# A change to a kernel

A Trainium2 kernel in raw Bass. Each change is traced through the code before it is run; then its result is given, and at the end why.

## The inputs

From the reference program:

~~~python
D_MODEL = 1024
BATCH = 1
SEQ = 1024
DEPTH = 2
DEC_BATCH = 8
DEC_SEQ = 1
PAST_LEN = 4096
PAGE_SIZE = 128
HEAD_DIM = 64
ROT_DIM = HEAD_DIM // 4
ROPE_THETA = 500000.0
DILATED_GROUPS = ((128, 1), (512, 4), (2048, 16))
N_GROUPS_A = len(DILATED_GROUPS)
N_HEADS_A = D_MODEL // HEAD_DIM
N_HEADS_B = D_MODEL // HEAD_DIM
N_KV_HEADS_B = 2
GQA_B = N_HEADS_B // N_KV_HEADS_B
WINDOW_B = 128
BLOCK_B = 128
D_FF = 2816
CONV_W = 3
N_MIXERS = 2
N_LAYERS_A = (DEPTH + 1) // 2
N_LAYERS_B = DEPTH // 2
ALPHA = (2.0 * DEPTH) ** 0.25
BETA = (8.0 * DEPTH) ** -0.25
LN_EPS = 1e-5
NEG_INF = -1e30
SCALE = 1.0 / math.sqrt(HEAD_DIM)
kernel_name = "hybrid_dilated_swa_sink_convffn_step"
~~~

The reference program's inputs, by name, type and shape:

~~~text
x_prompt: float32 [1, 1024, 1024]
x_sample: float32 [8, 1, 1024]
cache_a1: float32 [1, 8, 2, 128, 16, 64]
cache_a2: float32 [1, 8, 2, 512, 16, 64]
cache_a3: float32 [1, 8, 2, 2048, 16, 64]
cache_b: float32 [1, 8, 2, 128, 2, 64]
state_ffn: float32 [2, 8, 2, 2816]
w_qkv_a: float32 [1, 1024, 9216]
w_o_a: float32 [1, 1024, 1024]
w_qkv_b: float32 [1, 1024, 1280]
b_qkv_b: float32 [1, 1280]
sinks_b: float32 [1, 16]
w_o_b: float32 [1, 1024, 1024]
b_o_b: float32 [1, 1024]
w_up: float32 [2, 1024, 5632]
conv_w: float32 [2, 3, 2816]
conv_b: float32 [2, 2816]
w_down: float32 [2, 2816, 1024]
ln_g: float32 [2, 2, 1024]
ln_b: float32 [2, 2, 1024]
~~~

## The kernel

This version passes the check below. Parts that the changes do not touch are left out, as marked.

~~~python
import math
from contextlib import ExitStack
import numpy as np
import concourse.bass as bass
from concourse import mybir
F32 = mybir.dt.float32
F32R = mybir.dt.float32r
ALU = mybir.AluOpType
ACT = mybir.ActivationFunctionType
AX_X = mybir.AxisListType.X
P = 128
D = 1024
SEQ = 1024
NS = 8
T = SEQ + NS
PAST = 4096
HD = 64
NH = D // HD
ROT = HD // 4
THETA = 500000.0
GROUPS = ((128, 1), (512, 4), (2048, 16))
NG = len(GROUPS)
DIL = [d for _, d in GROUPS]
NKV_B = 2
# ... lines 25 to 28 left out
SCALE = 1.0 / math.sqrt(HD)
BIG = 1e30
KT = D // P
PAIRS = NH // 2
QT = SEQ // P
# ... lines 34 to 36 left out
CW = 352
KEYS = 128
def f32(ap):
    return ap.bitcast(F32)
def need(eng, sem, count):
    if isinstance(count, int) and count <= 0:
        return
    eng.wait_ge(sem, count)
# ... lines 45 to 48 left out
def semaphore(nc, name, sems):
    sems.append(nc.alloc_semaphore(name))
# ... lines 51 to 83 left out
SUPER = QT // 2
# ... lines 85 to 95 left out
def mixer_a(nc, x_hi, x_lo, dram, s_roll):
    ctx = ExitStack()
    sems = []
    with ctx:
        def sb(name, shape, dt=F32):
            return ctx.enter_context(nc.sbuf_tensor("a_" + name, shape, dt))
        def ps(name):
            return ctx.enter_context(nc.psum_tensor("a_" + name, [P, 512], F32))
        def sem(name):
            return semaphore(nc, "a_" + name, sems)
        raw = sb("raw", [P, 2, KT, P])
        v = sb("v", [P, QT, P])
        vt = sb("vt", [P, T])
        cos = sb("cos", [P, T])
        sin = sb("sin", [P, T])
        mask = sb("mask", [P, 2 * P])
        mask3 = sb("mask3", [P, P])
        ident = sb("ident", [P, P])
        ev = sb("ev", [P, 2, CW])
        rot = sb("rot", [P, CW])
        qp = sb("qp", [P, 2, CW])
# ... lines 117 to 127 left out
        qs, ks = (sb(name, [P, NG, PAIRS, NS]) for name in ("qs", "ks"))
# ... lines 129 to 131 left out
        with ExitStack() as lent:
            def sb_lent(name, shape, dt=F32R):
                return lent.enter_context(nc.sbuf_tensor("a_" + name, shape, dt))
# ... lines 135 to 141 stand in the diff
        pv_bank = ps("pv")
        x_bank = ps("vT_factors")
        s_const, s_xhi, s_xlo, s_sel, s_zero = (sem(x) for x in ("const", "xhi", "xlo", "selr", "zero"))
        x_in = [sem(f"x_in{i}") for i in range(KT)]
        w_in = [sem("w_in0"), sem("w_in1")]
        s_whi, s_wlo, s_gemm, s_evac = (sem(x) for x in ("whi", "wlo", "gemm", "evac"))
        s_shuf, s_t1, s_t2, s_qp, s_kq = (sem(x) for x in ("shuf", "t1", "t2", "qp", "kq"))
        kq_out = [sem("kq_out0"), sem("kq_out1")]
        s_vout, s_vtr, s_vev = (sem(x) for x in ("vout", "vtr", "vev"))
        s_scores, s_masked, s_probs, s_ptr, s_pt, s_pv, s_oev = (
            sem(x) for x in ("scores", "masked", "probs", "ptr", "pt", "pv", "oev"))
# ... lines 153 to 197 stand in the diff
        def steps(body):
            for u in range(-SUPER, NU + 2):
                body(u, u // SUPER, u % SUPER)
        def attends(u):
            return 0 <= u < NU
        def projects(i):
            return i + 1 < NI
        def pair_group(i):
            return divmod(i, NG)
        def merged(i, s):
            q, g = pair_group(i)
            if not 0 <= i < NI or q == 0 or g == 0 or s < 2:
                return None
            return q, 4 * (g - 1) + 2 * (s - 2)
# ... lines 212 to 217 stand in the diff
        def send_stats(queue, q):
            need(queue, s_stcp, q)
            need(queue, s_f, q - 1)
            queue.dma_start(dram["st_scr"], stT[:, :]).then_inc(s_stout, 16)
        def fetch_stats(queue, q, arrived, *which):
            need(queue, s_stout, q * 16)
            for w in which:
                src = dram["st_scr"][w * 48:(w + 1) * 48, :].rearrange("(g h j) i -> g (h j i)", g=NG, h=2)
                queue.dma_start(sr[:, w, 0, :], src[0].rearrange("(r i) -> r i", i=P)).then_inc(arrived, 16)
                for h in range(2):
                    row = src[1, h * SEQ:(h + 1) * SEQ].rearrange("(c b j i) -> b j c i", c=4, b=2, i=32)
                    for b in range(2):
                        queue.dma_start(
                            sr[8 * h + 4 * b:8 * h + 4 * b + 4, w, 1, :].rearrange("j (c i) -> j c i", c=4),
                            row[b]).then_inc(arrived, 16)
# ... lines 233 to 235 left out
        def store_merged(queue, p, tiles=slice(0, QT)):
            cols = slice(tiles.start * P, tiles.stop * P)
# ... lines 238 to 242 left out
        def _(sp_e):
            def load_block(b):
                need(sp_e, s_wlo, b - 1)
                sp_e.dma_start(raw[:, b % 2], dram["w_a"][b].rearrange("p (k c) -> p k c", k=KT)).then_inc(w_in[b % 2], 16)
# ... lines 247 to 253 left out
            for dst, name in ((cos, "cos"), (sin, "sin"), (mask, "mask_a"), (mask3, "mask_c"), (ident, "ident")):
                sp_e.dma_start(dst[:, :], dram[name]).then_inc(s_const, 16)
            sp_e.dma_start(vt[0:HD, 0:QT * P], dram["sel"]).then_inc(s_const, 16)
            load_block(2)
            pieces = [piece for it in range(4) for piece in roll_pieces(dram, it)]
# ... lines 259 to 286 stand in the diff
                if r < 3:
                    need(sp_e, s_qp, 6 * i1 + r + 1)
                    sp_e.dma_start(dram["kT"][g1][q1 * P:(q1 + 1) * P, off:off + width], qp[:, r % 2, 0:width]
                                   ).then_inc(kq_out[r % 2], 16)
            def body(u, i, s):
                q, g = pair_group(i)
                if attends(u):
                    roll(u)
                    if s == 0:
                        need(sp_e, s_evac, 9 * (i + 1))
# ... lines 297 to 323 stand in the diff
            sp_e.dma_start(dram["o_scr"].rearrange("(m p) s -> p m s", p=P)[:, :, SEQ:T], ot).then_inc(s_oout, 16)
            sp_e.wait_ge(s_oout, 16 * (PAIRS + 2))
            sp_e.wait_ge(s_vout, 16 * NI)
            sp_e.wait_ge(kq_out[0], 32 * NI)
            sp_e.wait_ge(kq_out[1], 16 * NI)
        @block.scalar
        def _(act):
            def split_w(b):
                act.wait_ge(w_in[b % 2], 16 * (b // 2 + 1))
                need(act, s_gemm, 3 * (b - 1))
                act.copy(w_hi[:, b % 2], raw[:, b % 2]).then_inc(s_whi, 1)
            split_w(0)
            for i in range(KT):
                act.wait_ge(x_in[i], 16)
                act.copy(x_hi[:, i, :], o[:, (i % 6) // NG, i % NG, :]).then_inc(s_xhi, 1)
# ... lines 339 to 346 left out
            def weigh(q):
                need(act, s_dd, q)
                act.activation(mw[:, :, :], dd[:, :, :], ACT.Exp).then_inc(s_mw, 1)
            def exponentials(u):
                i, s = divmod(u, SUPER)
                q, g = pair_group(i)
                for j in range(2):
                    w0 = first_key(u, j)
                    for h in range(2):
                        c = g * 16 + h * 8 + 2 * s + j
                        need(act, s_masked, 4 * u + 2 * j + h + 1)
                        act.activation(sp[:, u % 2, j, h, w0:], sp[:, u % 2, j, h, w0:], ACT.Exp,
                                       bias=st[:, q % 2, c:c + 1], scale=-1.0,
                                       accum_out=st[:, q % 2, 48 + c:49 + c]).then_inc(s_probs, 1)
            def evacuate_o(u):
# ... lines 362 to 367 stand in the diff
                act.copy(pair_tokens(o[:, q % 2, g, 0:SEQ], g, s), pair_shape(src, g)).then_inc(s_oev, 1)
            def turned_probs(u):
                need(act, s_pv, 2 * u)
                for j in range(2):
                    c0 = 2 * first_key(u, j)
                    need(act, s_ptr, 2 * u + j + 1)
                    act.copy(pt[:, j, c0:], pt_bank[j][:, c0:]).then_inc(s_pt, 1)
            def evacuate_v(u, i, s):
                need(act, s_vtr, 2 * i + s + 1)
                need(act, s_pv, 2 * (u - 1))
                act.copy(v[:, 4 * s:4 * s + 4, :].rearrange("p a b -> p (a b)"), x_bank[:, :]).then_inc(s_vev, 1)
# ... lines 379 to 409 left out
            def body(u, i, s):
# ... lines 411 to 427 left out
                if projects(i):
                    turned = TURNED_AT[s]
                    for k, c in enumerate(CHUNKS_AT[s]):
                        if s > 0 and k < len(turned):
                            class_turned(i + 1, turned[k])
# ... lines 433 to 448 stand in the diff
        def _(pool):
            def split_w(b):
                pool.wait_ge(s_whi, b + 1)
                pool.tensor_tensor(w_lo[:, b % 2], raw[:, b % 2], f32(w_hi[:, b % 2]), ALU.subtract).then_inc(s_wlo, 1)
            def turn(i1, r):
                g1, k = i1 % NG, 6 * i1 + r
                off, width = CHUNKS[r % 3]
                need(pool, s_evac, 9 * i1 + r + 1)
                need(pool, s_kq, k - 1)
                need(pool, kq_out[r % 2], (32, 16)[r % 2] * i1 + (0, 0, 16, 16, 32, 16)[r])
                pool.tensor_tensor(qp[:, r % 2, 0:width], ev[:, r % 2, 0:width], cos[:, off:off + width],
                                   ALU.mult).then_inc(s_t2, 1)
                need(pool, s_t1, k + 1)
# ... lines 462 to 504 stand in the diff
            pool.wait_ge(s_vout, 16 * NI)
            for g in range(NG):
                pool.dma_start(vs[:, g], dram["vT"][g].rearrange("(m p) s -> p m s", p=P)[:, :, SEQ:T]).then_inc(s_dvs, 16)
        @block.vector
        def _(dve):
# ... lines 510 to 513 left out
                                  ALU.subtract).then_inc(s_xlo, 1)
            dve.wait_ge(s_const, 16 * 6)
# ... lines 516 to 521 stand in the diff
            def plain(ap, g):
                return ap if g == 0 else ap.rearrange("r (i c) -> r i c", c=DIL[g])
            def step(q, idx, ins):
                ins.then_inc(s_dve, 1)
                need(dve, s_dve, q * 8 + (idx + 1 - 8))
            def differences(q):
                if q < PAIRS:
                    need(dve, s_srin, q * (16 * 14))
                else:
                    dve.wait_ge(s_lcp, 1)
# ... lines 532 to 537 left out
            def factors(q):
# ... lines 539 to 541 left out
                den = sr[:, 1]
# ... lines 543 to 554 left out
            def replicate_stats(w):
# ... lines 556 to 561 left out
                cols = st[:, (PAIRS - 1) % 2, 48 * w:48 * w + 48]
# ... lines 563 to 578 left out
            def mask_scores(u):
# ... lines 580 to 582 left out
                for j in range(2):
                    w0 = first_key(u, j)
                    for h in range(2):
# ... lines 586 to 588 left out
                        dve.tensor_tensor_reduce(out=sp[:, u % 2, j, h, w0:],
                                                 in0=s_bank[h][:, 2 * P * j + w0:2 * P * (j + 1)], in1=mk,
                                                 scale=1.0, scalar=3.0e38, op0=ALU.add, op1=ALU.min,
                                                 accum_out=st[:, q % 2, c:c + 1]).then_inc(s_masked, 1)
            def turn(i1, r):
# ... lines 594 to 599 left out
                dve.tensor_tensor(rot[:, 0:width], rot[:, 0:width], sin[:, off:off + width], ALU.mult).then_inc(s_t1, 1)
            def body(u, i, s):
                q, g = pair_group(i)
                i0, s0 = divmod(u - 1, SUPER)
                if merged(i0, s0):
# ... lines 605 to 612 stand in the diff
                if u == NU:
                    replicate_stats(0)
                if u == NU:
                    replicate_stats(1)
                if attends(u) and q > 0 and g == 1 and s < 2:
# ... lines 618 to 622 left out
            nd = [0]
            def ordered(ins):
# ... lines 625 to 639 stand in the diff
                ordered(dve.reciprocal(den[:, col], den[:, col]))
# ... lines 641 to 646 stand in the diff
                                                 None, ALU.mult)
                last.then_inc(s_dn, 1)
# ... lines 649 to 655 stand in the diff
                ordered(dve.tensor_tensor(ot2, ot2, pn[:, 2], ALU.add))
            def own_heads(half):
                if half == 0:
                    dve.wait_ge(s_ddiag, 16)
                dve.wait_ge(s_val, NG * (half + 1))
                for x in range(2):
                    cols = slice(512 * x, 512 * x + 512)
                    last = dve.tensor_tensor(om[half][:, cols], v_banks[half][x][:, :], diag[:, cols], ALU.mult)
# ... lines 664 to 675 stand in the diff
                    own_values()
                if j == 3:
# ... lines 678 to 680 left out
            dve.tensor_tensor(ot, pv_bank[:, 0:PAIRS * NS].rearrange("p (m s) -> p m s", m=PAIRS), ot2,
                              ALU.add).then_inc(s_dot, 1)
        @block.tensor
        def _(pe):
            def stats_transpose(q):
# ... lines 686 to 688 left out
                pe.transpose(x_bank[0:96, 0:P], st[:, (q - 1) % 2, :], ident[:, :]).then_inc(s_sttr, 1)
# ... lines 690 to 716 left out
            def scores(u):
# ... lines 718 to 723 left out
                for j in range(2):
                    t, w0 = 2 * s + j, first_key(u, j)
                    for h in range(2):
                        rows = slice(HD * h, HD * h + HD)
                        q_cols, k_cols = slice(t * P, (t + 1) * P), slice((t - 1) * P + w0, (t + 1) * P)
                        pe.matmul(s_bank[h][:, 2 * P * j + w0:2 * P * (j + 1)], kq[i % 2][rows, 1, q_cols],
                                  kq[i % 2][rows, 0, k_cols], start=True, stop=True).then_inc(s_scores, 1)
# ... lines 731 to 736 stand in the diff
                    need(pe, s_pt, 2 * u + j + 1)
                    b0 = first_key(u, j) // P
                    for b in range(b0, 2):
                        kt = 2 * s + j - 1 + b
                        for h in range(2):
                            c, rows = (2 * b + h) * P, slice(HD * h, HD * h + HD)
# ... lines 743 to 779 left out
            def body(u, i, s):
                if attends(u):
                    scores(u)
                if u == NU + 1:
# ... lines 784 to 793 stand in the diff
                    stats_transpose(stats_due(i, s))
                if merged(i, s):
                    spread_factors(*merged(i, s))
# ... lines 797 to 862 stand in the diff
                pe.wait_ge(s_dom, half + 1)
                dst = pv_bank[:, 0:PAIRS * NS].rearrange("p (m s) -> p m s", s=NS)
                for m in range(PAIRS):
                    last = pe.matmul(dst[:, m, 4 * half:4 * half + 4], om[half][:, m * P:(m + 1) * P], sel_b,
                                     start=True, stop=True)
# ... lines 868 to 881 stand in the diff
            gather_heads(0)
            for j in (4, 5):
                spread_factors(PAIRS, j)
            value_four(4)
# ... lines 886 to 894 left out
RING = 3
# ... lines 896 to 915 left out
NORM.sort(key=lambda x: x[2])
# ... lines 917 to 939 left out
def trunk(nc, x_hi, x_lo, banks, ring, zb, dram, layer):
# ... lines 941 to 945 left out
    with ctx:
        def sb(name, shape, dt=F32):
            return ctx.enter_context(nc.sbuf_tensor(f"t{layer}_" + name, shape, dt))
        def sem(name):
            return semaphore(nc, f"t{layer}_" + name, sems)
# ... lines 951 to 954 left out
        raw, w_hi, w_lo = ring
# ... lines 956 to 968 left out
        bias = sb("bias", [P, KT])
# ... lines 970 to 975 left out
        s_wlo = [sem("wlo_pool"), sem("wlo_dve")]
# ... lines 977 to 1476 left out
def mixer_b(nc, x_hi, x_lo, banks, ring, zb, dram):
    ctx = ExitStack()
    sems = []
    with ctx:
        def sb(name, shape, dt=F32):
            return ctx.enter_context(nc.sbuf_tensor("b_" + name, shape, dt))
        def sem(name):
            return semaphore(nc, "b_" + name, sems)
        raw, w_hi, w_lo = ring
        views = mixer_b_constants(zb)
        cos, sin, mask, ident, nsink, bias = (views[name] for name in ("cos", "sin", "mask", "ident", "nsink", "bias"))
# ... lines 1488 to 1492 left out
        vt = sb("vt", [P, T])
# ... lines 1494 to 1496 left out
        qp = sb("qp", [P, 2, CW])
# ... lines 1498 to 1504 left out
        den = sb("den", [P, 3, 2, 2])
        rden = sb("rden", [P, 3, 2, 2])
        qbd = sb("d_qbd", [P, NS, NKV_B, 16])
        vb = raw[:, 2, :].rearrange("p (b f) -> p b f", b=NS)
        kown = sb("d_kown", [P, NKV_B, NS])
        vs = sb("d_vs", [P, NKV_B, NS])
        probs = sb("d_probs", [P, 2, KEYS + 1])
        diag = sb("d_diag", [P, P])
        sel_h = sb("d_sel_h", [P, P])
        own = sb("d_own", [P, PAIRS, 4])
        own_x = sb("d_own_x", [P, 2, PAIRS, 4])
        dn = sb("d_dn", [P, 2, PAIRS, 4])
        pn = sb("d_pn", [P, PAIRS, NS])
# ... lines 1518 to 1522 left out
        nmx, dden, dts, des = (dsm[:, k, :] for k in range(4))
        kd = raw[:, 0:2, :].rearrange("p v (b k) -> p v b k", b=NS)
        om, pts = (sb(name, [P, 2, P])[:, :, :] for name in ("d_om", "d_pts"))
        kc = KEYS + 1
        gb = banks[6:8]
        gemm_bank = gb[0]
        s_bank, pt_bank, v_bank = banks[0:2], banks[2:4], banks[4:6]
        pv_bank = v_bank[0]
        s_prep, s_vt = sem("prep"), sem("vt")
        w_in = [sem("w_in0"), sem("w_in1")]
        s_whi, s_wlo, s_gemm, s_evac = (sem(x) for x in ("whi", "wlo", "gemm", "evac"))
        s_shuf, s_t1, s_t2, s_qp, s_rhi, s_rlo = (sem(x) for x in ("shuf", "t1", "t2", "qp", "rhi", "rlo"))
        r_out = [sem("r_out0"), sem("r_out1")]
        s_vout, s_vtr, s_vev = (sem(x) for x in ("vout", "vtr", "vev"))
# ... lines 1537 to 1541 left out
         s_dfin, s_dot) = (sem("d_" + x) for x in ("con", "k", "vs", "z", "key", "min", "exp", "es", "step", "norm", "tr", "pts",
                                                   "dn", "val", "om", "fin", "ot"))
# ... lines 1544 to 1550 left out
        TURNS = [(K0, 0), (Q0, 0), (K0, 1), (Q0, 1), (K0, 2), (Q0, 2)] + [(b, ch) for b in range(K1, NBLK) for ch in range(3)]
        HELD = (0, 2, 1, 3)
# ... lines 1553 to 1839 left out
            def ordered(ins):
                nd[0] += 1
                ins.then_inc(s_dstep, 1)
                dve.wait_ge(s_dstep, nd[0])
            def smallest():
                dve.wait_ge(s_dcon, 16 * 6)
                dve.wait_ge(s_dkey, 1)
                scores = gemm_bank[:, 0:2 * kc].rearrange("p (h c) -> p h c", h=2)[:, :, 1:]
                dve.tensor_scalar(dts, sink[:, 0:1].broadcast_to((P, 2)), -1.0, None, ALU.mult)
                ordered(dve.tensor_reduce(nmx, scores, op=ALU.min, axis=AX_X))
                ordered(dve.tensor_tensor(nmx, nmx, dts, ALU.min))
                dve.tensor_tensor(dts, nmx, sink[:, 0:1].broadcast_to((P, 2)), ALU.add).then_inc(s_dmin, 1)
            def normalise():
                dve.wait_ge(s_dexp, 2)
                dve.wait_ge(s_des, 1)
                ordered(dve.tensor_tensor(dden, dden, des, ALU.add))
                ordered(dve.reciprocal(dden, dden))
                dve.wait_ge(s_dz, 2)
                for half in range(2):
                    last = dve.tensor_scalar(probs[:, half, :], probs[:, half, :], dden[:, half:half + 1], None, ALU.mult)
                last.then_inc(s_dnorm, 1)
                dve.wait_ge(s_dnorm, 1)
                for half in range(2):
                    last = dve.tensor_scalar(dn[:, half], own[:, :, :], probs[:, half, KEYS:kc], None, ALU.mult)
                last.then_inc(s_dn, 1)
# ... lines 1865 to 1977 left out
            def key_products():
                pe.wait_ge(s_rhi, 3 * (2 + PAIRS))
                pe.wait_ge(s_evac, len(TURNS))
                pe.wait_ge(s_dk, 16 * 4)
                for half in range(2):
                    for own_key in range(2):
                        for kv in range(NKV_B):
                            for j in range(4):
                                b, c0 = 4 * half + j, half * kc + KEYS * own_key
                                rhs = kown[:, kv, b:b + 1] if own_key else kd[:, kv, b, :]
                                last = pe.matmul(gemm_bank[32 * j:32 * j + 16, c0:c0 + (1 if own_key else KEYS)],
                                                 qbd[:, b, kv, :], rhs, start=(kv == 0), stop=(kv == NKV_B - 1),
                                                 tile_position=(0, 32 * j))
                last.then_inc(s_dkey, 1)
# ... lines 1992 to 2044 left out
    for g, rows in ((2, 8), (1, 1), (0, 1), (3, 1)):
        src, dst = (dram["cache_b"], dram["roll_b"]) if g == 3 else (dram[f"cache{g}"], dram[f"roll{g}"])
# ... lines 2047 to 2060 left out
def build(nc, dram):
# ... lines 2062 to 2065 left out
    banks = [nc.alloc_psum_tensor(f"bank{i}", [P, 512], F32) for i in range(8)]
    ring = [nc.alloc_sbuf_tensor(name, [P, RING, KT * P], dt) for name, dt in (("raw", F32), ("w_hi", F32R), ("w_lo", F32R))]
# ... lines 2068 to 2073 left out
    with nc.Block() as block:
        @block.sync
        def _(sp):
            sp.wait_ge(s_roll, 16 * ROLLS)
def shape_constants():
# ... lines 2079 to 2083 left out
    cos, sin = np.ones((P, T), f), np.zeros((P, T), f)
    half = ROT // 2
# ... lines 2086 to 2091 left out
    out = dict(
        cos=cos, sin=sin, ident=np.eye(P, dtype=f),
# ... lines 2094 to 2108 left out
    own = lambda want: ((b4[:, None, None] == seqs) & want & real[:, None, None]).astype(f)
# ... lines 2110 to 2121 left out
def lay_out(x_prompt, x_sample, cache_a1, cache_a2, cache_a3, cache_b, state_ffn, w_qkv_a, w_o_a, w_qkv_b,
            b_qkv_b, sinks_b, w_o_b, b_o_b, w_up, conv_w, conv_b, w_down, ln_g, ln_b):
    ins = shape_constants()
    ins["xT"] = np.concatenate([x_prompt[0], x_sample[:, 0]], 0).T
    w = w_qkv_a[0].reshape(KT, P, NG, 3, PAIRS, P)[:, :, :, [1, 0, 2]]
    ins["w_a"] = w.transpose(4, 2, 3, 1, 0, 5).reshape(PAIRS * NG * 3, P, D)
    for g, cache in enumerate((cache_a1, cache_a2, cache_a3)):
# ... lines 2129 to 2135 stand in the diff
    twice = lambda a, kv: np.concatenate([a[..., HD * kv:HD * kv + HD]] * 2, -1)
    ins["w_b"] = weight_blocks(np.concatenate([twice(wk, 0), twice(wk, 1), wv, wq], 1))
    ins["bias_b"] = feature_tiles(np.concatenate([twice(bk, 0), twice(bk, 1), bv, bq]))
    ins["sinks"] = sinks_b[0]
    ins["sink_rows"] = np.tile(np.pad(sinks_b[0], (0, 32 - NH)), 4)[:, None]
# ... lines 2141 to 2158 left out
def kernel(**inputs):
    import concourse.bacc as bacc
    from concourse.bass_utils import run_bass_kernel_spmd
    ins = lay_out(**{k: np.asarray(v) for k, v in inputs.items()})
    nc = bacc.Bacc("TRN2", target_bir_lowering=False, num_devices=1)
    dram = {k: nc.dram_tensor(k, v.shape, F32, kind="ExternalInput").ap() for k, v in ins.items()}
    dram.update({k: nc.dram_tensor(k, s, F32, kind="ExternalOutput").ap() for k, s in OUTPUTS.items()})
    dram.update({k: nc.dram_tensor(k, s, F32, kind="Internal").ap() for k, s in SCRATCH.items()})
# ... lines 2167 to 2184 left out
~~~

## The check

Each version is built for the chip and then run in the instruction-level simulator with its race detector on. The run must end, and the outputs must be finite and agree with the reference within bounds. A version can fail by a data race, a semaphore race, a deadlock, NaN or inf, wrong values, a read of memory that it has not written, or a refusal by the build. The simulator fills memory that was never written with NaN and refuses most reads of bytes that still belong to an earlier tile.

## Change 1, to the kernel above

~~~diff
--- before.py
+++ after.py
@@ -135,7 +135,11 @@
             w_hi = sb_lent("w_hi", [P, 2, KT, P])
             w_lo = sb_lent("w_lo", [P, 2, KT, P])
             kq = [sb_lent(f"kq{i}", [P, 2, SEQ], F32) for i in range(2)]
-        units_kv = sb("units_kv", [P, 12, KT, P])
+        units_kv = sb("units_kv", [P, 13, KT, P])
+        kacc = sb("d_kacc", [P, 2, NG * (KEYS + 1)])
+        qbd = sb("d_qbd", [P, NS, 16])
+        own_qk = sb("d_own_qk", [P, NG, NS, 16])
+        head_rows = sb("d_head_rows", [P, 2])
         gb = [ps(f"gemm{i}") for i in range(2)]
         s_bank = [ps(f"scores{i}") for i in range(2)]
         pt_bank = [ps(f"probsT{i}") for i in range(2)]
@@ -153,45 +157,40 @@
         s_sttr, s_stcp, s_stout, s_srin, s_dve, s_dd, s_mw, s_f, s_fb, s_fbm, s_fbr, s_oout = (
             sem(x) for x in ("sttr", "stcp", "stout", "srin", "dve", "dd", "mw", "f", "fb", "fbm", "fbr", "oout"))
         s_rep, s_lst, s_lcp = (sem(x) for x in ("replicas", "last_stats", "last_copied"))
-        s_dcon, s_dvs, s_ddiag, s_qz, s_gz, s_qbd, s_key, s_val = (
-            sem("d_" + x) for x in ("con", "vs", "diag", "qz", "gz", "qbd", "key", "val"))
+        s_dcon, s_dvs, s_ddiag, s_qz, s_gz, s_qbd, s_key, s_val, s_kadd, s_ownk, s_own = (
+            sem("d_" + x) for x in ("con", "vs", "diag", "qz", "gz", "qbd", "key", "val", "kadd", "ownk", "own"))
         s_dmin, s_dexp, s_dstep, s_dnorm, s_dtr, s_dpts, s_dn, s_dfin, s_dpn, s_dom, s_dot = (
             sem("d_" + x) for x in ("min", "exp", "step", "norm", "tr", "pts", "dn", "fin", "pn", "om", "ot"))
-        ring = [raw[:, 0]] + [units_kv[:, k] for k in (0, 2, 4, 5, 8, 9, 1, 3, 10, 11, 6, 7)]
+        k_unit = units_kv[:, 8]
+        ring = [units_kv[:, k] for k in (9, 10, 11, 12)] + [raw[:, 0]]
+        ring += [units_kv[:, k] for k in (0, 2, 4, 5, 1, 3, 8, 6, 7)]
         RD = len(ring)
         d_in = [sem(f"d_unit{i}") for i in range(RD)]
-        qbd = [x.rearrange("p (b m c) -> p b m c", b=NS, m=KT) for x in (
-            cos[:, 0:NS * KT * 16], sin[:, 0:NS * KT * 16], raw[:, 1].rearrange("p a b -> p (a b)"))]
+        s_kin = sem("d_key_in")
         flat = ev[:, :, :].rearrange("p a b -> p (a b)")
         vs = flat[:, 0:192].rearrange("p (g m s) -> p g m s", g=NG, m=PAIRS)
         sel_h, sel_b, nmx, den = rot[:, 0:128], rot[:, 128:132], rot[:, 132:134], rot[:, 134:136]
         own = rot[:, 136:168].rearrange("p (m s) -> p m s", m=PAIRS)
         spread, one = rot[:, 168:313], rot[:, 312:313]
-        own_qk = qp[:, :, :].rearrange("p a b -> p (a b)")[:, 0:NG * NS * 16].rearrange("p (g b c) -> p g b c", g=NG, b=NS)
         only1, only2 = spread[:, 0:32], spread[:, 32:48]
         rows1 = spread[:, 48:112].rearrange("p (h b r) -> p h b r", h=2, b=2)
         rows2 = spread[:, 112:144].rearrange("p (h r) -> p h r", h=2)
         copies1 = [o[:, 0, 1 + w, 0:512].rearrange("p (b x i) -> p b x i", b=2, i=32) for w in range(2)]
         copies2 = [o[:, 0, 1 + w, 512:768].rearrange("p (x e) -> p x e", x=16) for w in range(2)]
         last_bank = x_bank, pt_bank[0]
-        probs = vt[:, 0:2 * NG * (KEYS + 1)].rearrange("p (h c) -> p h c", h=2)
+        probs = kacc[:, :, :]
         dn = vt[:, 776:968].rearrange("p (h g m s) -> p h g m s", h=2, g=NG, m=PAIRS)
         turned_sp = sp[:, :, :, :, :].rearrange("p a b c d -> p (a b c d)")
-        pts = turned_sp[:, 0:768].rearrange("p (h g r) -> p h g r", h=2, g=NG)
+        pts = vt[:, 0:768].rearrange("p (h g r) -> p h g r", h=2, g=NG)
         pn = turned_sp[:, 768:960].rearrange("p (g m s) -> p g m s", g=NG, m=PAIRS)
         ot, ot2 = (turned_sp[:, a:a + 64].rearrange("p (m s) -> p m s", m=PAIRS) for a in (960, 1024))
         om = [cos[:, 0:D], sin[:, 0:D]]
         diag = raw[:, 1].rearrange("p a b -> p (a b)")
-        key_bank, v_banks = gb, (s_bank, pt_bank)
+        v_banks = gb, s_bank
         kc = KEYS + 1
-        units = [("k", g, b) for g in range(NG) for b in range(NS)]
-        units += [("v", g, b) for half in range(2) for g in range(NG) for b in range(4 * half, 4 * half + 4)]
-        fours = len(units) // 8
-        before, slot_of, loads = [], [], []
-        for i in range(len(units)):
-            before.append(None if i < 9 or 16 <= i < 20 else i - 9 if i < 16 else i - RD)
-            slot_of.append(i if i < 9 else i - 7 if before[i] is None else slot_of[before[i]])
-            loads.append(1 if before[i] is None else loads[before[i]] + 1)
+        key_cols = pv_bank[:, 2 * P:4 * P].rearrange("p (h k) -> p h k", h=2)
+        own_cols = gb[1][:, 0:2 * NG].rearrange("p (h g) -> p h g", h=2)
+        units = [(g, b) for half in range(2) for g in range(NG) for b in range(4 * half, 4 * half + 4)]
         NI = PAIRS * NG
         NB = NI * 3
         NU = NI * SUPER
@@ -212,6 +211,11 @@
         def stats_due(i, s):
             q, g = pair_group(i)
             return q if 0 <= i < NI and q > 0 and g == 0 and s == 2 else None
+        def key_step(i):
+            return 0 if i == NI - 1 else 1
+        def keys_by(u):
+            i, s = divmod(u, SUPER)
+            return min(i + (1 if s >= key_step(i) else 0), NI)
         def first_key(u, j):
             i, s = divmod(u, SUPER)
             return (1 - blocks_before(i % NG, 2 * s + j)) * P
@@ -259,28 +263,28 @@
             def roll(u):
                 for dst, src in pieces[2 * u:2 * u + 2]:
                     sp_e.dma_start(dst, src).then_inc(s_roll, 16)
-            def load_unit(i):
-                kind, g, b = units[i]
-                slot, prior = slot_of[i], before[i]
-                if i == 0:
+            def load_key(i):
+                q, g = pair_group(i)
+                need(sp_e, s_key, i)
+                sp_e.dma_start(k_unit, dram["k_dec0"][g * PAIRS + q]).then_inc(s_kin, 16)
+            def load_value(i):
+                g, b = units[i]
+                if i >= RD:
+                    sp_e.wait_ge(s_val, (i - RD) // 4 + 1)
+                elif i == 4:
                     sp_e.wait_ge(s_wlo, NB - 1)
-                elif i < 3:
+                elif i in (5, 6):
                     sp_e.wait_ge(s_gemm, 3 * (NB - 1))
-                elif i < 7:
+                elif i in (7, 8):
                     sp_e.wait_ge(s_scores, 4 * (NU - SUPER))
-                elif i < 9:
+                elif i in (9, 10):
                     sp_e.wait_ge(s_gemm, 3 * NB)
-                elif prior is None:
+                elif i == 11:
+                    sp_e.wait_ge(s_key, NI)
+                elif i > 11:
                     sp_e.wait_ge(s_scores, 4 * NU)
-                elif prior < len(units) // 2:
-                    sp_e.wait_ge(s_key, prior // 4 + 1)
-                else:
-                    sp_e.wait_ge(s_val, prior // 4 + 1 - fours)
-                if kind == "k":
-                    sp_e.dma_start(ring[slot], dram["k_dec0"][g * NS + b]).then_inc(d_in[slot], 16)
-                else:
-                    src = dram[f"cache{g}"][b, 1].rearrange("(k s) f -> k s f", s=DIL[g])[:, 0, :]
-                    sp_e.dma_start(ring[slot], src.rearrange("k (a f) -> k a f", a=KT)).then_inc(d_in[slot], 16)
+                src = dram[f"cache{g}"][b, 1].rearrange("(k s) f -> k s f", s=DIL[g])[:, 0, :]
+                sp_e.dma_start(ring[i % RD], src.rearrange("k (a f) -> k a f", a=KT)).then_inc(d_in[i % RD], 16)
             def store_turned(i1, r):
                 q1, g1 = pair_group(i1)
                 off, width = CHUNKS[r % 3]
@@ -297,27 +301,34 @@
                         sp_e.dma_start(dram["vT"][g][q * P:(q + 1) * P, :], vt[:, :]).then_inc(s_vout, 16)
                 if s in SPLIT_AT and i + 2 < NI:
                     load_block(3 * (i + 1) + SPLIT_AT[s] + 2)
-                if u == NU - SUPER - 3:
-                    load_unit(0)
+                if attends(u + SUPER) and s == 2:
+                    load_key(i + 1)
+                if u == SUPER:
+                    for k in range(4):
+                        load_value(k)
+                if u == NU - SUPER - 1:
+                    load_value(4)
                 if projects(i):
                     for r in TURNED_AT[s]:
                         store_turned(i + 1, r)
                 if u == NU - SUPER - 1:
-                    for k in range(1, 7):
-                        load_unit(k)
+                    for k in range(5, 9):
+                        load_value(k)
                 if stats_due(i, s):
                     send_stats(sp_e, stats_due(i, s))
                     fetch_stats(sp_e, stats_due(i, s), s_srin, 0, 1)
                 if attends(u) and q >= 2 and g == 0 and s == 1:
                     store_merged(sp_e, q - 2)
             steps(body)
-            for k in range(7, len(units) // 2 + RD):
-                load_unit(k)
-            sp_e.wait_ge(s_key, fours)
+            for k in (9, 10):
+                load_value(k)
+            sp_e.wait_ge(s_wlo, NB)
             sp_e.dma_start(diag, dram["diag0"]).then_inc(s_ddiag, 16)
+            for k in range(11, RD):
+                load_value(k)
             store_merged(sp_e, PAIRS - 2)
-            for k in range(len(units) // 2 + RD, len(units)):
-                load_unit(k)
+            for k in range(RD, len(units)):
+                load_value(k)
             for layer in range(2):
                 sp_e.dma_start(dram["roll_ffn"][layer], dram["ffn_rows"][layer, :, 1, :]).then_inc(s_roll, 16)
             sp_e.wait_ge(s_dot, 1)
@@ -362,6 +373,7 @@
                 i, s = divmod(u, SUPER)
                 q, g = pair_group(i)
                 need(act, s_pv, 2 * u + 2)
+                need(act, s_key, keys_by(u + 2))
                 if g == 0 and s == 0:
                     need(act, s_oout, 16 * (q - 1))
                 src = pv_bank[:, 0:2 * P].rearrange("p (i q) -> p i q", i=2)
@@ -433,16 +445,21 @@
                         if s == 0 and k == 2:
                             class_turned(i + 1, turned[0])
                         evacuate(i + 1, c)
+                if u == NU - 2:
+                    for half in range(2):
+                        act.wait_ge(s_dmin, half + 1)
+                        act.activation(probs[:, half, :], probs[:, half, :], ACT.Exp, scale=-1.0,
+                                       bias=nmx[:, half:half + 1], accum_out=den[:, half:half + 1]).then_inc(s_dexp, 1)
+                if u in (NU - 1, NU):
+                    half = u - (NU - 1)
+                    if half == 0:
+                        act.wait_ge(s_vout, 16 * NI)
+                        act.wait_ge(s_vtr, 2 * NI)
+                    act.wait_ge(s_dtr, half + 1)
+                    act.copy(pts[:, half, :, :].rearrange("p g r -> p (g r)"), gb[half][:, 0:NG * P]).then_inc(s_dpts, 1)
             steps(body)
             copy_last_stats(1)
             weigh(PAIRS)
-            for half in range(2):
-                act.wait_ge(s_dmin, half + 1)
-                act.activation(probs[:, half, :], key_bank[half][:, 0:NG * kc], ACT.Exp, scale=-1.0,
-                               bias=nmx[:, half:half + 1], accum_out=den[:, half:half + 1]).then_inc(s_dexp, 1)
-                for g in range(NG):
-                    act.wait_ge(s_dtr, half * NG + g + 1)
-                    act.copy(pts[:, half, g, :], (pv_bank, gb[0])[(half * NG + g) % 2][:, 0:P]).then_inc(s_dpts, 1)
             for half in range(2):
                 store_merged(act, PAIRS - 1, slice(4 * half, 4 * half + 4))
         @block.gpsimd
@@ -462,43 +479,40 @@
                 need(pool, s_t2, k + 1)
                 pool.tensor_tensor(qp[:, r % 2, 0:width], rot[:, 0:width], qp[:, r % 2, 0:width],
                                    ALU.add).then_inc(s_qp, 1)
+            def sample_queries(i):
+                q, g = pair_group(i)
+                need(pool, s_kq, 6 * (i + 1))
+                need(pool, s_key, i)
+                if g == 0:
+                    pool.memset(qbd[:, :, :], 0.0).then_inc(s_qz, 1)
+                    pool.wait_ge(s_qz, q + 5)
+                heads = slice(2 * q, 2 * q + 2)
+                of_head = head_rows[:, :].unsqueeze(1).broadcast_to((P, NS, 2))
+                pool.tensor_tensor(qbd[:, :, heads], qs[:, g, q, :].unsqueeze(2).broadcast_to((P, NS, 2)), of_head,
+                                   ALU.mult).then_inc(s_qbd, 1)
+                pool.wait_ge(s_qbd, i + 1)
+                pool.tensor_tensor(own_qk[:, g, :, heads], qbd[:, :, heads],
+                                   ks[:, g, q, :].unsqueeze(2).broadcast_to((P, NS, 2)), ALU.mult).then_inc(s_own, 1)
             pool.memset(vt[HD:P, 0:QT * P], 0.0).then_inc(s_zero, 1)
             pool.wait_ge(s_zero, 1)
             split_w(0)
+            pool.memset(own_qk[:, :, :, :], 0.0).then_inc(s_qz, 1)
+            pool.memset(head_rows[:, :], 0.0).then_inc(s_qz, 1)
+            pool.wait_ge(s_qz, 2)
+            for h in range(2):
+                pool.memset(head_rows[HD * h:HD * h + HD, h:h + 1], 1.0).then_inc(s_qz, 1)
+                pool.wait_ge(s_qz, 3 + h)
             def body(u, i, s):
                 if s in SPLIT_AT and 3 * (i + 1) + SPLIT_AT[s] < NB:
                     split_w(3 * (i + 1) + SPLIT_AT[s])
                 if i == -1 and s == 0:
                     pool.wait_ge(s_const, 16 * 6)
+                if attends(u) and s == 0:
+                    sample_queries(i)
                 if projects(i):
                     for r in TURNED_AT[s]:
                         turn(i + 1, r)
             steps(body)
-            pool.wait_ge(s_wlo, NB)
-            pool.memset(qbd[2], 0.0).then_inc(s_qz, 1)
-            pool.wait_ge(s_t2, 6 * NI)
-            pool.memset(qbd[0], 0.0).then_inc(s_qz, 1)
-            pool.wait_ge(s_t1, 6 * NI)
-            pool.memset(qbd[1], 0.0).then_inc(s_qz, 1)
-            pool.wait_ge(s_kq, 6 * NI)
-            pool.wait_ge(s_qz, NG)
-            for g in range(NG):
-                for h in range(2):
-                    rows = slice(HD * h, HD * h + HD)
-                    dst = qbd[g][rows].rearrange("r b m c -> r b (m c)")[:, :, h:h + 18 * (PAIRS - 1) + 1:18]
-                    last = pool.tensor_copy(dst, qs[rows, g].rearrange("r m s -> r s m"))
-            last.then_inc(s_qbd, 1)
-            pool.wait_ge(s_qbd, 1)
-            pool.wait_ge(kq_out[0], 32 * NI)
-            pool.wait_ge(kq_out[1], 16 * NI)
-            pool.memset(own_qk, 0.0).then_inc(s_qz, 1)
-            pool.wait_ge(s_qz, NG + 1)
-            for g in range(NG):
-                for h in range(2):
-                    rows = slice(HD * h, HD * h + HD)
-                    last = pool.tensor_tensor(own_qk[rows, g, :, h:16:2], qs[rows, g].rearrange("r m s -> r s m"),
-                                              ks[rows, g].rearrange("r m s -> r s m"), ALU.mult)
-            last.then_inc(s_qbd, 1)
             pool.wait_ge(s_qp, 6 * NI)
             for dst, name in ((sel_h, "sel_h"), (sel_b, "sel_b"), (own, "own"), (spread, "spread")):
                 pool.dma_start(dst, dram[name]).then_inc(s_dcon, 16)
@@ -516,6 +530,7 @@
             dve.wait_ge(s_zero, 1)
             dve.tensor_copy(f_both[:, :, :].rearrange("r g t -> r (g t)"), vt[:, 0:NG * P]).then_inc(s_sel, 1)
             dve.tensor_copy(sel[:, :, :].rearrange("r j f -> r (j f)"), vt[:, 0:QT * P]).then_inc(s_sel, 1)
+            dve.memset(pv_bank[:, 2 * P:4 * P], 0.0).then_inc(s_gz, 1)
             dve.wait_ge(s_sel, 2)
             def natural(ap3, g):
                 return ap3[:, g, :] if g == 0 else ap3[:, g, :].rearrange("r (c i) -> r i c", c=DIL[g])
@@ -605,8 +620,18 @@
                     merge_tile(merged(i0, s0)[0], merged(i0, s0)[1] + 1)
                 if attends(u):
                     mask_scores(u)
+                if attends(u) and s == key_step(i):
+                    add_keys(i)
                 if u == NU - SUPER:
-                    clear_keys()
+                    dve.wait_ge(s_evac, 9 * NI)
+                    dve.memset(gb[1][:, 0:2 * NG], 0.0).then_inc(s_gz, 1)
+                if u == NU - 3:
+                    own_keys()
+                    smallest()
+                if u == NU - 1:
+                    for half in range(2):
+                        normalise(half)
+                    own_probs()
                 turned = list(TURNED_AT[s]) if projects(i) else []
                 if turned and s > 0:
                     turn(i + 1, turned.pop(0))
@@ -625,15 +650,24 @@
                 nd[0] += 1
                 ins.then_inc(s_dstep, 1)
                 dve.wait_ge(s_dstep, nd[0])
-            def clear_keys():
-                dve.wait_ge(s_evac, 9 * NI)
+            def add_keys(i):
+                q, g = pair_group(i)
+                cols = kacc[:, :, g * kc:g * kc + KEYS]
+                dve.wait_ge(s_key, i + 1)
+                need(dve, s_oev, SUPER * i + key_step(i) - 1)
+                need(dve, s_kadd, i + 1 - NG)
+                if q == 0:
+                    dve.tensor_copy(cols, key_cols).then_inc(s_kadd, 1)
+                else:
+                    dve.tensor_tensor(cols, cols, key_cols, ALU.add).then_inc(s_kadd, 1)
+            def own_keys():
+                dve.wait_ge(s_ownk, 1)
+                ordered(dve.tensor_copy(kacc[:, :, KEYS:NG * kc:kc], own_cols))
+            def smallest():
+                dve.wait_ge(s_dcon, 64)
+                dve.wait_ge(s_kadd, NI)
                 for half in range(2):
-                    dve.memset(key_bank[half][:, 0:NG * kc], 0.0).then_inc(s_gz, 1)
-            def smallest(half):
-                dve.wait_ge(s_dcon, 64)
-                dve.wait_ge(s_key, fours - 1 + half)
-                dve.tensor_reduce(nmx[:, half:half + 1], key_bank[half][:, 0:NG * kc], op=ALU.min,
-                                  axis=AX_X).then_inc(s_dmin, 1)
+                    dve.tensor_reduce(nmx[:, half:half + 1], kacc[:, half, :], op=ALU.min, axis=AX_X).then_inc(s_dmin, 1)
             def normalise(half):
                 col = slice(half, half + 1)
                 dve.wait_ge(s_dexp, half + 1)
@@ -641,6 +675,8 @@
                 dve.tensor_scalar(probs[:, half, :], probs[:, half, :], den[:, col], None, ALU.mult).then_inc(s_dnorm, 1)
             def own_probs():
                 dve.wait_ge(s_dnorm, 2)
+                dve.wait_ge(s_vout, 16 * NI)
+                dve.wait_ge(s_vtr, 2 * NI)
                 for half in range(2):
                     for g in range(NG):
                         last = dve.tensor_scalar(dn[:, half, g], own, probs[:, half, g * kc + KEYS:g * kc + KEYS + 1],
@@ -649,7 +685,7 @@
             def own_values():
                 dve.wait_ge(s_dvs, 16 * NG)
                 dve.wait_ge(s_dfin, 1)
-                ordered(dve.tensor_copy(pn, gb[1][:, 0:NG * PAIRS * NS].rearrange("p (g m s) -> p g m s", g=NG, m=PAIRS)))
+                ordered(dve.tensor_copy(pn, pt_bank[1][:, 0:NG * PAIRS * NS].rearrange("p (g m s) -> p g m s", g=NG, m=PAIRS)))
                 for g in range(NG):
                     ordered(dve.tensor_tensor(pn[:, g], pn[:, g], vs[:, g], ALU.mult))
                 ordered(dve.tensor_tensor(ot2, pn[:, 0], pn[:, 1], ALU.add))
@@ -664,12 +700,7 @@
                 last.then_inc(s_dom, 1)
             steps(body)
             differences(PAIRS)
-            smallest(0)
-            normalise(0)
             factors(PAIRS)
-            smallest(1)
-            normalise(1)
-            own_probs()
             for j in range(QT):
                 merge_tile(PAIRS, j)
                 if j == 1:
@@ -731,6 +762,7 @@
             def weigh_values(u):
                 i, s = divmod(u, SUPER)
                 need(pe, s_oev, u)
+                need(pe, s_kadd, keys_by(u + 1))
                 if s in (0, 2):
                     need(pe, s_vev, 2 * i + 1 + s // 2)
                 for j in range(2):
@@ -784,10 +816,20 @@
                     spread_stats(0)
                 if attends(u - 2):
                     weigh_values(u - 2)
+                if attends(u) and s == key_step(i):
+                    key_products(i)
+                if u == NU - 3:
+                    own_products()
                 if u == NU + 1:
                     spread_stats(1)
                 if attends(u - 1):
                     transpose_probs(u - 1)
+                if u == NU - 1:
+                    turn_probs(0)
+                if u == NU:
+                    turn_probs(1)
+                    value_four(0)
+                    value_four(1)
                 if attends(u) and s < 2:
                     transpose_v(i, s)
                 if stats_due(i, s):
@@ -797,66 +839,56 @@
                 if projects(i):
                     for c in CHUNKS_AT[s]:
                         chunk(i + 1, c)
-                elif u >= NU - SUPER:
-                    key_four(u - (NU - SUPER))
                 if merged(i, s):
                     spread_factors(merged(i, s)[0], merged(i, s)[1] + 1)
-            def arrived(i):
-                for j in range(4):
-                    pe.wait_ge(d_in[slot_of[i + j]], 16 * loads[i + j])
-            def key_four(n):
-                i, (_, g, b0) = 4 * n, units[4 * n]
-                half = b0 // 4
-                if n == 0:
-                    pe.wait_ge(s_qbd, 1)
-                if n < 2:
-                    pe.wait_ge(s_gz, n + 1)
-                arrived(i)
-                c0 = g * kc
-                for m in range(KT):
-                    for j in range(4):
-                        pe.matmul(key_bank[half][32 * j:32 * j + 16, c0:c0 + KEYS], qbd[g][:, b0 + j, m, :],
-                                  ring[slot_of[i + j]][:, m, :], start=(m == 0), stop=(m == KT - 1),
-                                  tile_position=(0, 32 * j))
-                if n == 0:
-                    pe.wait_ge(s_qbd, 2)
-                    pe.wait_ge(s_dcon, 64)
-                for j in range(4):
-                    last = pe.matmul(key_bank[half][32 * j:32 * j + 16, c0 + KEYS:c0 + KEYS + 1], own_qk[:, g, b0 + j, :],
-                                     one, start=True, stop=True, tile_position=(0, 32 * j))
+            def key_products(i):
+                q, g = pair_group(i)
+                if i == 0:
+                    pe.wait_ge(s_gz, 1)
+                pe.wait_ge(s_qbd, i + 1)
+                pe.wait_ge(s_kin, 16 * (i + 1))
+                need(pe, s_kadd, i)
+                for b in range(NS):
+                    half, j = divmod(b, 4)
+                    last = pe.matmul(key_cols[32 * j:32 * j + 16, half, :], qbd[:, b, :], k_unit[:, b, :],
+                                     start=True, stop=True, tile_position=(0, 32 * j))
                 last.then_inc(s_key, 1)
+            def own_products():
+                pe.wait_ge(s_dcon, 64)
+                pe.wait_ge(s_own, NI)
+                pe.wait_ge(s_gz, 2)
+                for g in range(NG):
+                    for b in range(NS):
+                        half, j = divmod(b, 4)
+                        last = pe.matmul(own_cols[32 * j:32 * j + 16, half, g:g + 1], own_qk[:, g, b, :], one,
+                                         start=True, stop=True, tile_position=(0, 32 * j))
+                last.then_inc(s_ownk, 1)
             def turn_probs(half):
                 pe.wait_ge(s_dnorm, half + 1)
                 for g in range(NG):
-                    k = half * NG + g
-                    need(pe, s_dpts, k - 1)
-                    if k == 0:
-                        pe.wait_ge(s_oev, NU)
-                    pe.transpose((pv_bank, gb[0])[k % 2][:, 0:P], probs[:, half, g * kc:g * kc + KEYS], ident[:, :]
-                                 ).then_inc(s_dtr, 1)
+                    last = pe.transpose(gb[half][:, g * P:(g + 1) * P], probs[:, half, g * kc:g * kc + KEYS], ident[:, :])
+                last.then_inc(s_dtr, 1)
             def value_four(n):
-                i, (_, g, b0) = 4 * n + len(units) // 2, units[4 * n + len(units) // 2]
-                half = b0 // 4
-                arrived(i)
-                if n % NG == 0:
-                    pe.wait_ge(s_dpts, NG * (half + 1))
-                if n == 0:
+                half, g = divmod(n, NG)
+                for j in range(4):
+                    i = 4 * n + j
+                    pe.wait_ge(d_in[i % RD], 16 * (i // RD + 1))
+                pe.wait_ge(s_dpts, 2)
+                if n == NG:
                     pe.wait_ge(s_masked, 4 * NU)
-                if n == NG:
-                    pe.wait_ge(s_pt, 2 * NU)
-                    pe.wait_ge(s_lcp, 2)
                 for x in range(2):
                     for j in range(4):
                         rows = slice(32 * j, 32 * j + 32)
-                        rhs = ring[slot_of[i + j]].rearrange("p a b -> p (a b)")[:, 512 * x:512 * x + 512]
+                        rhs = ring[(4 * n + j) % RD].rearrange("p a b -> p (a b)")[:, 512 * x:512 * x + 512]
                         last = pe.matmul(v_banks[half][x][rows, :], pts[:, half, g, rows], rhs, start=(g == 0),
                                          stop=(g == NG - 1), tile_position=(0, 32 * j))
                 last.then_inc(s_val, 1)
             def spread_own():
                 pe.wait_ge(s_dn, 1)
+                pe.wait_ge(s_pt, 2 * NU)
                 for half in range(2):
                     for g in range(NG):
-                        dst = gb[1][:, g * PAIRS * NS:(g + 1) * PAIRS * NS].rearrange("p (m s) -> p m s", s=NS)
+                        dst = pt_bank[1][:, g * PAIRS * NS:(g + 1) * PAIRS * NS].rearrange("p (m s) -> p m s", s=NS)
                         last = pe.matmul(dst[:, :, 4 * half:4 * half + 4], sel_h, dn[:, half, g], start=True, stop=True)
                 last.then_inc(s_dfin, 1)
             def gather_heads(half):
@@ -868,14 +900,10 @@
                 if half:
                     last.then_inc(s_dfin, 1)
             steps(body)
-            turn_probs(0)
-            value_four(0)
-            value_four(1)
+            spread_own()
+            value_four(2)
             for j in (0, 1):
                 spread_factors(PAIRS, j)
-            turn_probs(1)
-            spread_own()
-            value_four(2)
             for j in (2, 3):
                 spread_factors(PAIRS, j)
             value_four(3)
@@ -2129,7 +2157,7 @@
         ins[f"cache{g}"] = cache[0].reshape(NS, 2, cache.shape[3], D)
     ins["cache_b"] = cache_b[0].reshape(NS, 2, KEYS, NKV_B * HD)
     ins["k_dec0"] = np.concatenate([
-        ins[f"cache{g}"][:, 0, ::DIL[g]].reshape(NS, KEYS, KT, P).transpose(0, 3, 2, 1) for g in range(NG)])
+        ins[f"cache{g}"][:, 0, ::DIL[g]].reshape(NS, KEYS, PAIRS, P).transpose(2, 3, 0, 1) for g in range(NG)])
     ins["k_dec1"] = ins["cache_b"][:, 0].transpose(0, 2, 1)[:, :, None, :]
     wq, wk, wv = np.split(w_qkv_b[0], (NH * HD, NH * HD + P), axis=1)
     bq, bk, bv = np.split(b_qkv_b[0], (NH * HD, NH * HD + P))
~~~

### Trace

**1. Hunks.** Constants: NI=24, NB=72, SUPER=4, NU=96, kc=129.
- Allocation: `units_kv` 12→13 slots; new `kacc` [P,2,387], `qbd`, `own_qk`, `head_rows`.
- Views: new `s_kadd, s_ownk, s_own, s_kin`; `k_unit`=slot 8; RD=14; `probs`→`kacc`; `pts`→`vt[0:768]`; `v_banks`=`gb, s_bank`; `key_cols`=`pv_bank[256:512]`; `own_cols`=`gb[1][0:6]`.
- `key_step`, `keys_by` added.
- SP: `load_key`, `load_value`; `diag` waits `s_wlo`.
- ACT: `evacuate_o` waits `s_key`; decode exp at u=94, `pts` copies at u=95,96.
- Pool: `sample_queries` and memsets; tail block removed.
- DVE: `pv_bank` memset, `add_keys`, `own_keys`, `smallest`; `pn` read from `pt_bank[1]`.
- PE: `weigh_values` waits `s_kadd`; `key_products`, `own_products`; `turn_probs` into `gb`; `spread_own` into `pt_bank[1]`.
- Host: `k_dec0` becomes [24,128,8,128].

**2. Space.** Growth is 4096+3096+512+1536+8 = 9248 bytes per partition. The declarations of `o`, `sp`, `pt`, `sr` are left out, so the total cannot be formed.

**3. Three engines on `pv_bank`.** Can the key write at step u=4i+key_step(i) meet another engine's access?
- i=5, u=21: PE issues `weigh_values(19)` (waits `s_oev`≥19, so evacuation 18 is done), then `key_products(5)` (waits `s_kadd`≥5).
- `evacuate_o(19)` waits `s_key`≥keys_by(21)=6, so it follows the key write.
- `add_keys(5)` waits `s_key`≥6 and `s_oev`≥20, so it follows evacuation 19.
- `weigh_values(20)` waits `s_kadd`≥keys_by(21)=6; evacuation 20 follows it through `s_pv`.
- i=0, u=1: waits `s_gz`≥1 (the memset); `add_keys(0)` needs `s_oev`≥0; `weigh_values(0)` needs `s_kadd`≥1.
- i=23, u=92: `evacuate_o(90)` needs keys_by(92)=24, `add_keys(23)` needs `s_oev`≥91, `weigh_values(91)` needs 24.

The accesses form one chain. The Trainium skill, "PSUM — Partial Sum Buffer", warns that a first matmul clears the bits of its whole bank and quadrant, not the data. Each key matmul is its own group and is issued between `weigh_values` calls. Rows 16–31 of each quadrant keep the memset's zero.

**4. Keys and queries.** `load_key(0)` is issued at u=-2 and `load_key(23)` at u=90. `load_key(i)` waits `s_key`≥i, which covers the previous read and leaves one DMA in flight on `s_kin`. The lent tensors take 4×8 KiB = slots 0–7, so slots 8–12 are free early. `k_dec0[g*8+q]` is [feature, batch, key], matching `k_unit[:, b, :]`.

`s_qz` reaches 2, 3, 4 in the prologue, then q+5 per pair. At g==0 the memset clears the previous pair's columns; `need(pool, s_key, i)` covers PE's read of `qbd`.

Does the rewrite of `qbd` race Pool's own read for `own_qk`, since `s_own` is not waited on? Between calls, `turn` waits `need(pool, s_t2, k + 1)` on a later Pool instruction. The Trainium skill, "GPSIMD Engine Reference", says completion needs all eight cores and a core starts the next instruction after finishing its share. `turn` runs for every i≤22, so the read is over. All Pool operands are in SBUF.

**5. `kacc`.** q=0 copies, later pairs add; `s_kadd`≥i-2 is the previous trip of the same g. Each pair contributes only rows 2q, 2q+1. Slice `128:387:129` gives columns 128, 257, 386, written by `own_keys` under `ordered`. `smallest` then waits `s_kadd`≥24, so all 387 columns are written. `add_keys` has one PSUM input.

**6. Decode chain, u=92…96.**
- DVE 92: `s_evac`≥216, memset of `gb[1][0:6]`, `s_gz`=2.
- PE 93: `own_products` waits `s_dcon`, `s_own`≥24, `s_gz`≥2. Pool's last loop work is at u=92, so its DMAs do not depend on step 93.
- ACT 94: exp of each half after `s_dmin`.
- DVE 95: `normalise` after `mask_scores(95)`, whose scores precede `turn_probs(0)` on PE.
- `turn_probs` writes `gb[half][0:384]` after `s_dnorm`, which lies behind DVE's `s_evac` wait and the ordered `own_cols` read.
- `pts` (0:768) and `dn` (776:968) are disjoint; both writers wait `s_vout`≥384 and `s_vtr`≥48, met by steps 92 and 93.
- `value_four(0)` overwrites both `gb` banks only after `s_dpts`≥2.

The printed lines hold no cycle. The place of `evacuate_o` in ACT's body is left out.

**7. Value ring.**
- i=0–3: slots 9–12, untouched before.
- i=4: `raw[:,0]`, last block 70, `s_wlo`≥71.
- i=5,6: slots 0,2 (`w_hi[0]`, `w_lo[0]`), `s_gemm`≥213.
- i=7,8: `kq0`, last used by i=22, `s_scores`≥368.
- i=9,10: slots 1,3, `s_gemm`≥216.
- i=11: `k_unit`, `s_key`≥24.
- i=12,13: `kq1`, `s_scores`≥384.
- i=14–17 wait `s_val`≥1, 18–21 ≥2, 22–23 ≥3; ring positions 8,9 belong to `value_four(2)`.

PE waits 16, then 32 from i=14. `value_four(2)` needs 8–11, all issued before load 14. `units` order matches `divmod(n, NG)`.

**8. Removed waits.**
- `s_wlo`≥NB for `raw[:,1]` now stands on SP before the `diag` load.
- `s_t2`/`s_t1` guarded `cos`/`sin`. `om` is written by DVE after `s_dcon`≥64, whose DMAs Pool issues after `s_qp`≥144; the last `s_qp` add waited on both.
- `s_oev`≥NU guarded `pv_bank`. `gather_heads(0)` now relies on `s_dom`, which DVE raises after `factors(PAIRS)` and the merges of tiles 0 to 3. ACT issues `weigh(PAIRS)` after evacuation 95 on a queue that the Trainium skill, "PSUM — Partial Sum Buffer", calls strict FIFO. The waits inside `factors` and `merge_tile` are left out.
- `s_pt`≥192 moved to `spread_own` with `pt_bank[1]`; `s_lcp` guarded `pt_bank[0]`, which the values no longer use.
- `s_masked`≥384 moved to n=3, the first write of `s_bank`.
- `pn` and `ot2` in `sp` are written after `s_dfin`≥1, raised by a matmul that waited `s_pt`≥192, so every transpose of `sp` is done.

**9. Weighing.** No printed line gives a fault. What stays possible rests on unseen lines: first a build refusal for the extra 9 KiB, then a cycle if `evacuate_o(u-2)` sat behind ACT work needing DVE's later step-u instructions. The riskiest new access is the key matmul into `pv_bank`, closed by `need(act, s_key, keys_by(u + 2))`, `need(dve, s_oev, SUPER * i + key_step(i) - 1)` and `need(pe, s_kadd, keys_by(u + 1))`. The version is expected to pass.

Verdict before the run: it passes the check (chance of passing: 68 in 100).

### Result

The version passed the check. It also gave the right result on a Trainium2 chip.

## Why change 1 passed

A near version failed with a data race:

~~~text
PsumBankConflict: PSUM bank conflict (core 0): PE WRITE(a_pv) and the earlier DVE READ(a_pv) both use PSUM bank 6, partitions 0-31, and nothing orders them: the earlier instruction is DVE instruction #42 and engine PE is only synchronized with DVE instructions through #41.
Prior Instruction I-5038 : DVE TensorCopy wait:S[a_d_key]>=1 out=[dt.float32@a_d_kacc_set:[[774, 128], [387, 2], [1, 128]]] in=[dt.float32@a_pv_set+256:[[512, 128], [1, 256]]]  update:S[a_d_kadd]++1
[cut]
~~~

From that version to this one (the hunks that bear on the fault; 6 others are left out):

~~~diff
--- before.py
+++ after.py
@@ -214,4 +214,7 @@
         def key_step(i):
             return 0 if i == NI - 1 else 1
+        def keys_by(u):
+            i, s = divmod(u, SUPER)
+            return min(i + (1 if s >= key_step(i) else 0), NI)
         def first_key(u, j):
             i, s = divmod(u, SUPER)
@@ -371,4 +374,5 @@
                 q, g = pair_group(i)
                 need(act, s_pv, 2 * u + 2)
+                need(act, s_key, keys_by(u + 2))
                 if g == 0 and s == 0:
                     need(act, s_oout, 16 * (q - 1))
@@ -649,4 +655,5 @@
                 cols = kacc[:, :, g * kc:g * kc + KEYS]
                 dve.wait_ge(s_key, i + 1)
+                need(dve, s_oev, SUPER * i + key_step(i) - 1)
                 need(dve, s_kadd, i + 1 - NG)
                 if q == 0:
@@ -756,4 +763,5 @@
                 i, s = divmod(u, SUPER)
                 need(pe, s_oev, u)
+                need(pe, s_kadd, keys_by(u + 1))
                 if s in (0, 2):
                     need(pe, s_vev, 2 * i + 1 + s // 2)
~~~

The exposed place is `pv_bank`. The change puts `key_cols = pv_bank[:, 2 * P:4 * P]` in the bank whose first `2 * P` columns `evacuate_o` reads. The rule comes from the Trainium skill, "PSUM — Partial Sum Buffer": two engines on one bank and quadrant collide even at different columns.

The message names DVE's copy `dve.tensor_copy(cols, key_cols)`, I-5038, which waits for `a_d_key` ≥ 1 and so is `add_keys(0)`, and a PE write to `a_pv` with nothing between them. The printed message does not name the PE instruction. It is likely `weigh_values(0)`, the next PE write to that bank after `key_products(0)`; `key_products(1)` already waits for `need(pe, s_kadd, i)`. In the near version `weigh_values` did not wait on `s_kadd`.

This version adds `need(pe, s_kadd, keys_by(u + 1))`. For u=0, `keys_by(1)` is 1, the increment that this copy raises. Message and skill page agree.

Two more waits close the other pairs: `need(act, s_key, keys_by(u + 2))` puts ACT's read after the key matmuls, and `need(dve, s_oev, SUPER * i + key_step(i) - 1)` puts DVE's read after ACT's. No run of a version lacking only one of these is shown. Before the change neither `key_products` nor `add_keys` existed; the keys went to `gb`.

The trace in hindsight. Step 3 decided it: "`weigh_values(0)` needs `s_kadd`≥1" is the wait the near version lacked. 

Several steps rested on left-out lines. Steps 3 and 6 assumed `evacuate_o(u - 2)` in ACT's body. Step 7 assumed that the lent tensors overlay slots 0–7 in order and that `raw[:, 0]` last holds block 70. Step 8 assumed the waits in `factors` and `merge_tile`. Step 2 could not form a total.

The result settles both doubts of step 9: the build accepted the extra 9248 bytes per partition and no cycle arose. The race detector also reported no race between `gather_heads` and the last evacuation.

To carry over. When a change places a second result in unused columns of a PSUM bank that a pipeline already uses, list every TensorE write and every ScalarE or VectorE access to that bank in step order, and find a semaphore wait between each neighbouring pair of different engines. Include the wait from the new reader to the old writer's next trip, with the count worked out for the first and last trip.
